# A change to a kernel

A Trainium2 kernel in raw Bass. Each change is traced through the code before it is run; then its result is given, and at the end why.

## The inputs

From the reference program:

~~~python
D_MODEL = 2048
BATCH = 1
SEQ = 256
DEPTH = 2
MIX_WIDTH = 2048
CONV_WIDTH = 1024
CONV_KERNEL = 31
MOBA_HEADS = 8
MOBA_HEAD_DIM = 128
MOBA_WIDTH = MOBA_HEADS * MOBA_HEAD_DIM
MOBA_BLOCK = 256
MOBA_TOPK = 3
MOBA_QCHUNK = 32
EVEN_IN = 3 * CONV_WIDTH + 4 * MOBA_WIDTH
DSA_HEADS = 16
DSA_HEAD_DIM = 128
DSA_WIDTH = DSA_HEADS * DSA_HEAD_DIM
Q_LORA = 512
KV_LORA = 256
IDX_HEADS = 16
IDX_DIM = 64
DSA_TOPK_MAX = 256
DSA_QCHUNK = 128
ODD_IN = Q_LORA + KV_LORA + IDX_DIM + IDX_HEADS + DSA_WIDTH
N_EVEN = (DEPTH + 1) // 2
N_ODD = DEPTH // 2
EPS = 1e-6
CHUNK = 64
N_MIXERS = 3
DA_HEAD_DIM = 128
DA_HEADS = D_MODEL // (2 * DA_HEAD_DIM)
DA_VALUE_DIM = 2 * DA_HEAD_DIM
Q_BLOCK = 128
S5_GROUP = 16
S5_GROUPS = D_MODEL // S5_GROUP
S5_STATE = 64
S5_DT_MIN = 0.001
S5_DT_MAX = 0.1
RET_QK_DIM = 256
RET_HEADS = D_MODEL // RET_QK_DIM
RET_V_DIM = 2 * RET_QK_DIM
ROPE_BASE = 10000.0
D_FF = 4 * D_MODEL
N_A = (DEPTH + N_MIXERS - 1) // N_MIXERS
N_C = DEPTH // N_MIXERS
def setup_inputs(seed=0):
    out = dict(first_inputs(seed))
    for name, value in second_inputs(seed + 1).items():
        if name != "x":
            out[name + "_2"] = value
    return out
def setup_inputs(seed=0):
    import zlib
    import numpy as np
    out = dict(_drawn_inputs(seed))
    spreads = {}
    factors = {'even_norm': 6.215,
     'even_b_glu': 7.424,
     'even_b_dw': 4.061,
     'even_conv_ln_g': 6.694,
     'even_conv_ln_b': 7.648,
     'even_b_pw': 4.753,
     'odd_norm': 3.673,
     'odd_q_norm': 5.036,
     'odd_kv_norm': 8.0,
     'odd_ik_ln_g': 5.045,
     'odd_ik_ln_b': 5.931,
     'norm_mlp_2': 2.677,
     'norm_final_2': 7.773,
     'a_subln_2': 3.842,
     'b_a_re_2': 64.0,
     'b_a_im_2': 35.128,
     'b_log_dt_2': 40.256,
     'b_b_re_2': 49.576,
     'b_b_im_2': 49.48,
     'b_c_re_2': 50.024,
     'b_c_im_2': 48.88}
    for name, (base, spread) in spreads.items():
        noise = np.random.default_rng([zlib.crc32(name.encode()), seed]).standard_normal(out[name].shape)
        drawn = base * np.exp(spread * noise) if base else spread * noise
        out[name] = jnp.asarray(drawn.astype(out[name].dtype))
    for name, factor in factors.items():
        out[name] = (out[name] * factor).astype(out[name].dtype)
    return out
~~~

## The kernel

This version passes the check below. Parts that the changes do not touch are left out, as marked.

~~~python
from contextlib import ExitStack
import itertools
import math
import numpy as np
import concourse.bass as bass
from concourse import mybir
ALU = mybir.AluOpType
ACT = mybir.ActivationFunctionType
AX = mybir.AxisListType
F32 = mybir.dt.float32
F32R = mybir.dt.float32r
I32 = mybir.dt.int32
# ... lines 13 to 15 left out
RS = 4
# ... lines 17 to 27 left out
NCOLS = _n
# ... lines 29 to 34 left out
    def up(self, key, by=1):
        self.n += by
        self.at[key] = self.n
        return self.sem, by
# ... lines 39 to 46 left out
def build_program(nc, t):
    top = ExitStack()
    signals = []
    def sb(name, shape, dt=F32, ctx=top):
        return ctx.enter_context(nc.sbuf_tensor(name, shape, dt))
    def sig(name):
        signals.append(Signal(top.enter_context(nc.semaphore(f"s_{name}"))))
        return signals[-1]
    RAW = sb("RAW", [128, NR, 2048])
    ctx = ExitStack()
# ... lines 57 to 64 stand in the diff
    WL = sb("WL", [128, RS, 1024], F32R, ctx)
    ctx.close()
    ctx = ExitStack()
    sb("pad_rd", [128, RS * 1024 - 1280], ctx=ctx)
    RD = [sb("RD2", [128, 2, 4, 160], ctx=ctx)]
    ctx.close()
    sb("places_wl", [128, RS, 1024])
    X = sb("X", [128, 2, D])
    sb("pad_a1", [128, 112])
    ctx = ExitStack()
    A1h = sb("A1h", [128, 16, 256], F32R, ctx)
    A1l = sb("A1l", [128, 16, 256], F32R, ctx)
    ctx.close()
    HT = sb("HT", [128, 16, 256])
    US = sb("US", [128, 64, 64])
    GU = US[:, :, :].rearrange("p (a b) c -> p a (b c)", b=4)
    CV = sb("CV", [128, 640])
    CID = sb("CID", [128, 256])
    ST = sb("ST", [128, 64])
    NS = sb("NS", [128, 64])
    DG = sb("DG", [128, 256])
    RB = sb("RB", [128, 256])
    G = [top.enter_context(nc.psum_tensor(f"G{i}", [128, 512], F32)) for i in range(4)]
    TB = [top.enter_context(nc.psum_tensor(f"T{i}", [128, 512], F32)) for i in range(4)]
    PARITY = CV[:, NCOLS:NCOLS + 2]
# ... lines 90 to 94 left out
    ctx = ExitStack()
# ... lines 96 to 115 left out
    ctx = ExitStack()
# ... lines 117 to 131 left out
    CQ, IK, IKT, IQ = zv(0, 2, 512), zv(1024, 2, 128), zv(1280, 256), zv(1536, 8, 256)
# ... lines 133 to 136 left out
    ctx = ExitStack()
# ... lines 138 to 155 left out
    TC = sb("TC", [128, 64, 64], ctx=ctxs)
    TS = sb("TS", [128, 64, 64], ctx=ctxs)
    LAM = sb("LAM", [128, 2, 8, 64], ctx=ctxs)
# ... lines 159 to 163 left out
    TCF, TSF = (t.rearrange("p a b -> p (a b)") for t in (TC[:, :, :], TS[:, :, :]))
    BR = [TCF[:, 1024 * i:1024 * i + 1024] for i in range(2)]
# ... lines 166 to 172 left out
    CDQ = [VAR5[:, 512 * i:512 * i + 512].rearrange("p (a b) -> p a b", b=128) for i in range(2)]
# ... lines 174 to 178 left out
    MAG = M4[:, :]
# ... lines 180 to 185 stand in the diff
        B = [(sb(f"Bh{i}0", [128, 8, 256], F32R, ctx), sb(f"Bl{i}0", [128, 8, 256], F32R, ctx))]
        RE = [sb(f"RE{i}{j}", [128, 512], ctx=ctx) for j in range(2)]
        SQ = [sb(f"SQ{i}{j}", [128, 512], ctx=ctx) for j in range(2)]
        B.append((sb(f"Bh{i}1", [128, 8, 256], F32R, ctx), sb(f"Bl{i}1", [128, 8, 256], F32R, ctx)))
        return [b[0] for b in B], [b[1] for b in B], RE, SQ
    ctx = ExitStack()
    MLP = [mlp_memory(0, ctx)]
    ctx.close()
# ... lines 194 to 204 stand in the diff
    A3h = sb("A3h", [128, 16, 256], F32R, ctx)
# ... lines 206 to 212 left out
    def col(name, i=0, n=1):
        return CV[:, COLS[name] + i:COLS[name] + i + n]
    def pairs(ap):
        return ap.rearrange("p (a b) -> p a b", b=256)
    chunks, SHAPE, first_chunk, STEPS, G_of = [], {}, {}, {}, {}
    turn = itertools.cycle((0, 2))
# ... lines 219 to 221 left out
        first_chunk[tag], STEPS[tag] = len(chunks), steps
# ... lines 223 to 228 left out
        first_chunk[tag] = len(chunks)
# ... lines 230 to 266 left out
    def mlp_weights(l):
        w1, w2 = t["mlp_w1_2"][l], t["mlp_w2_2"][l]
        for s in range(9):
# ... lines 270 to 272 left out
            if s > 0:
# ... lines 274 to 279 stand in the diff
    mlp_weights(1)
    halves = [(c, h) for c, ch in enumerate(chunks) if ch[2] for h in range(2)]
    half_of = {ch: n for n, ch in enumerate(halves)}
    def first_half(tag):
        return half_of[first_chunk[tag], 0]
    def last_half(tag):
        return first_half(tag) + SHAPE[tag][0] // 2 - 1
# ... lines 287 to 300 left out
    c_mk, c_kg, c_io, c_par = sig("c_mk"), sig("c_kg"), sig("c_io"), sig("c_par")
    raw_b, raw_c = [sig(f"raw_b{i}") for i in range(2)], [sig(f"raw_c{i}") for i in range(2)]
# ... lines 303 to 305 left out
    n_h = sig("n_h")
# ... lines 307 to 332 left out
    p_gen = sig("p_gen")
    sp_w, sp_r = sig("sp_w"), sig("sp_r")
    c_t, c_c = sig("c_t"), sig("c_c")
# ... lines 336 to 344 stand in the diff
    wt_t, wt_c = sig("wt_t"), sig("wt_c")
    f_mm, f_c = sig("f_mm"), sig("f_c")
# ... lines 347 to 349 left out
    scan = sig("scan")
    x_rot = sig("x_rot")
    x_sum = sig("x_sum")
    fd_mm = sig("fd_mm")
    y_mm = sig("y_mm")
    y_sum = sig("y_sum")
    gelu = sig("gelu")
    g_hi = sig("g_hi")
    g_low = sig("g_low")
# ... lines 359 to 361 left out
    def by_phase(b, m, j):
# ... lines 363 to 368 stand in the diff
        return (x_up if tag[:2] == "gg" else ev_d)[tag, 1]
    def head_out(h):
        return raw_read[first_chunk[f"uv{h // 8}"]] if h % 8 == 7 else o_t["o", h]
    def taken(tag, i):
        if tag == "s5_y":
            return y_sum[14 + i]
        if tag == "s5_w":
            return wt_c[15]
        return ev_a[tag, i] if (tag, i) in ev_a.at else ev_d[tag, i]
    FIRST = (("sq", 0), None, ("sq", 1), ("turn", 4), ("turn", 5), ("turn", 6), ("turn", 7), ("sq", 2), ("sq", 3),
             ("scale", 0), ("rows", 0))
    HEADS_E = [s for h in range(9) for s in ((("scores", h),) if h < 8 else ()) +
               ((("turn", h - 1), ("pv", h - 1)) if h else ())]
# ... lines 382 to 392 stand in the diff
        def step(n):
            for _ in range(n):
                next(side[0], None)
        def beside(steps):
            side[0] = itertools.chain(side[0], steps)
        def finish():
            for _ in side[0]:
                pass
        def mm(out, lhsT, rhs, start, stop):
            return e.matmul(out, lhsT, rhs, start=start, stop=stop, skip_group_check=True)
        def gemm(tag, Ah, Al, ready=None, soon=None):
            kts, N, fm, order = SHAPE[tag]
            B, pair = G_of[tag], G.index(G_of[tag][0]) // 2
            for i in range(2):
                if pair in on_pair:
                    e.wait_ge(*taken(on_pair[pair], i))
            on_pair[pair] = tag
            seen = 0
            for h in range(kts // 2):
                n = next(half)
                e.wait_ge(*w_lo[n])
                for j in range(2):
                    kt = order[h // 2] + 2 * (h % 2) + j
# ... lines 416 to 429 left out
                    else:
                        for i in range(2):
                            o = B[i][:, 0:N]
                            tk = slice(128 * i, 128 * i + 128)
# ... lines 434 to 451 left out
        def norm_block(ph, blk, tag):
            yield
            for p in (2 * blk, 2 * blk + 1):
                e.wait_ge(*x_ready(tag))
                norm_turn(ph, p)
                yield
# ... lines 458 to 468 left out
        for blk in range(2):
# ... lines 470 to 696 left out
        def outputs_a(i):
# ... lines 698 to 703 left out
            for h in hs:
# ... lines 705 to 713 left out
                mm(T[:, 256:512], pT[:, 256:384], v1, False, True).then_inc(*pv_mm.up(("a", h)))
# ... lines 715 to 725 left out
        for i in range(4):
# ... lines 727 to 730 left out
            gemm(f"av{i}", A1h, A1l)
            finish()
            beside(outputs_a(i))
        def ao_ready(kt):
            if kt % 2 == 0:
                e.wait_ge(*o_l["a", kt // 2])
        for i in range(4):
# ... lines 738 to 744 stand in the diff
                    for i in range(2):
                        gemm(f"m{l}u{s}{i}", Ah, Al, None if s or i else a_ready(f"m{l}"))
                if s > 0:
                    o = (s - 1) % 2
                    for i in range(4):
                        gemm(f"m{l}d{s - 1}{i}", Bh[o], Bl[o],
# ... lines 751 to 756 stand in the diff
                if n in C_STEPS:
                    q = C_STEPS.index(n)
                    e.wait_ge(*p_gen["cd", q])
                    if q:
                        e.wait_ge(*c_c[q - 1])
                    for i in range(2):
                        for c in range(4):
# ... lines 764 to 771 stand in the diff
                e.wait_ge(*wt_c[a - 1])
            else:
                for i in range(2):
                    e.wait_ge(*taken(on_pair[1], i))
            for i in range(2):
                for m in range(4):
# ... lines 778 to 786 stand in the diff
            tk.then_inc(*f_mm.up(a))
        def drive(a):
            T = TB[a % 2]
            e.wait_ge(*wt_c[a])
            e.wait_ge(*u_sc[a])
            if a >= 2:
                e.wait_ge(*b_rot[a - 2])
            for i in range(2):
                for m in range(4):
                    tk = mm(T[:, 256 * i + 64 * m:256 * i + 64 * m + 64], WT[a % 2][:, i, m, :], US[:, 4 * a + m, :],
                            True, True)
# ... lines 798 to 804 stand in the diff
        def readout(a):
# ... lines 806 to 831 stand in the diff
        mlp(1, A3h, A3l, None)
    def act(e):
        half, split, limit, side = itertools.count(), [0], [BEFORE_OO], [iter(())]
        def step(n):
            for _ in range(n):
                next(side[0], None)
        def beside(steps):
            side[0] = itertools.chain(side[0], steps)
# ... lines 840 to 842 left out
        def fn(out, in_, func, scale=1.0, bias=0.0):
            return e.activation(out, in_, func, scale=scale, bias=bias)
        def copy(out, in_, scale=1.0):
            return e.activation(out, in_, ACT.Copy, scale=scale, bias=0.0)
        def summed(out, in_, func, total, bias=0.0):
            return e.activation(out, in_, func, scale=1.0, bias=bias, accum_out=total)
        def split_next():
            n = split[0]
            split[0] += 1
            c, h = halves[n]
            N = chunks[c][1][1]
            if h == 0:
                e.wait_ge(*w_in[c % NR][c])
            if n >= RS:
                e.wait_ge(*w_read[n - RS])
            copy(WH[:, n % RS, 0:2 * N], RAW[:, c % NR, h * 2 * N:(h + 1) * 2 * N]).then_inc(*w_hi.up(n))
        def gemm(tag, soon=None):
            for h in range(SHAPE[tag][0] // 2):
                n = next(half)
                while split[0] < min(n + RS, limit[0], len(halves)):
                    split_next()
                if soon is not None and h == 1:
                    soon()
                step(STEPS[tag])
        def norm_high(ph, p, Ah, gains):
            T = pairs(TB[2 + p % 2][:, :])
            e.wait_ge(*n_t[ph, p])
            if ph == "s":
# ... lines 871 to 873 left out
                a.then_inc(*n_h.up((ph, p)))
                return
            copy(Ah[:, 2 * p, :], T[:, 0, :], gains(2 * p))
            copy(Ah[:, 2 * p + 1, :], T[:, 1, :], gains(2 * p + 1)).then_inc(*n_h.up((ph, p)))
        def squares(ph, blk, *ready):
            for w in ready:
                e.wait_ge(*w)
            for i in range(2):
                if blk:
# ... lines 883 to 891 stand in the diff
                    yield
        def root(tmp, m, key):
            e.wait_ge(*d_step[key, "mean"])
            fn(tmp, m, ACT.Sqrt).then_inc(*a_step.up((key, "root")))
        def exps(p, st, key):
# ... lines 897 to 905 left out
        def take_fm(tag, dst, c0):
            for i in range(2):
                e.wait_ge(*whole_bank(tag, i))
                copy(dst[:, c0 + 2 * i:c0 + 2 * i + 2, :], pairs(G_of[tag][i][:, :])).then_inc(*ev_a.up((tag, i)))
        def take_tm(tag, dst, n0, ready):
            for i in range(2):
# ... lines 912 to 914 left out
                copy(dst[:, i, n0:n0 + 512], G_of[tag][i][:, :], RC[i]).then_inc(*ev_a.up((tag, i)))
# ... lines 916 to 926 left out
        for blk in range(2):
# ... lines 928 to 1098 left out
        limit[0] = BEFORE_UV
# ... lines 1100 to 1168 left out
        def mlp_gain(l):
            return lambda k: col("norm_mlp", 16 * l + k)
        for i in range(4):
            gemm(f"ao{i}")
# ... lines 1173 to 1179 stand in the diff
                    for nb in range(2):
                        tag = f"m{l}u{s}{nb}"
                        gemm(tag)
                        for i in range(2):
                            k = 4 * nb + 2 * i
                            e.wait_ge(*whole_bank(tag, i))
                            if s or nb:
                                e.wait_ge(*(ev_d[f"m{l}u{s}0", i] if nb else ev_d[f"m{l}u{s - 1}1", i]))
                            fn(pairs(RE[i][:, :]), pairs(G_of[tag][i][:, :]), ACT.Relu).then_inc(*m_relu.up((tag, i)))
                            e.wait_ge(*ev_d[tag, i])
                            if s >= 2:
                                e.wait_ge(*w_read[last_half(f"m{l}d{s - 2}3")])
                            copy(Bh[s % 2][:, k:k + 2, :], pairs(SQ[i][:, :])).then_inc(*m_h.up((l, s, k // 2)))
                if s > 0:
# ... lines 1194 to 1205 stand in the diff
                if n - 8 in C_STEPS:
                    q = C_STEPS.index(n - 8)
                    e.wait_ge(*c_t[q])
                    if q:
                        e.wait_ge(*p_gen["r", 4 * q - 1])
                    for i in range(2):
                        T = TB[2 + i][:, :].rearrange("p (a b) -> p a b", b=32)
                        copy(CTM[i], T)
                        copy(CTD[i][0:64], T[0:64, :, 0:16])
                        a = copy(CTD[i][64:128], T[64:128, :, 16:32])
                    a.then_inc(*c_c.up(q))
                if n in T_STEPS:
                    yield from tables(T_STEPS.index(n))
                yield
        def tables(q):
            k, v = TS[:, 16 * q:16 * q + 16, :], TC[:, 16 * q:16 * q + 16, :]
            e.wait_ge(*t_arg[q, 0])
            e.activation(k, v, ACT.Copy, scale=1.0, bias=MAGIC).then_inc(*t_tab.up((q, 0)))
            e.wait_ge(*t_tab[q, 0])
            e.activation(k, k, ACT.Copy, scale=1.0, bias=-MAGIC).then_inc(*t_tab.up((q, 1)))
# ... lines 1226 to 1232 left out
                e.wait_ge(*d_step["hpi"])
# ... lines 1234 to 1241 stand in the diff
                e.wait_ge(*b_mm[a - 2])
            for i in range(2):
                c = copy(WT[a % 2][:, i, :, :], G[2 + i][:, :].rearrange("p (a b) -> p a b", b=128))
            c.then_inc(*wt_c.up(a))
        def within(a):
            e.wait_ge(*f_mm[a])
            if a >= 2:
# ... lines 1249 to 1261 stand in the diff
                o = GU[32 * m:32 * m + 32, 4 * q:4 * q + 4, :].rearrange("p a (k j) -> p a j k", j=4)[:, :, j, :]
                g = fn(o, YS[q % 2][32 * j:32 * j + 32, :, m, :], ACT.Gelu_apprx_tanh)
            g.then_inc(*gelu.up((q, m)))
# ... lines 1265 to 1285 stand in the diff
        e.wait_ge(*gelu[3, 3])
        e.dma_start(GR2[:, :], t["final2_row"]).then_inc(*c_row2.up("c", 16))
        for b in range(4):
            gemm(f"gl{b}")
            for i in range(2):
                e.wait_ge(*whole_bank(f"gl{b}", i))
                if b:
                    e.wait_ge(*x_up[f"gg{b - 1}", i])
                copy(VL[i][:, :], G_of[f"gl{b}"][i][:, :]).then_inc(*ev_a.up((f"gl{b}", i)))
# ... lines 1295 to 1303 left out
        for k, i in ((0, 0), (0, 1), (1, 0), (2, 0)):
            xs = X[:, i, 512 * k:512 * k + 512]
            e.wait_ge(*gain[k, i])
            copy(xs, xs, RC[i]).then_inc(*fin_a.up((k, i)))
    def dve(e):
        half, split, limit, side = itertools.count(), [0], [BEFORE_OO], [iter(())]
# ... lines 1310 to 1312 left out
        def beside(steps):
            side[0] = itertools.chain(side[0], steps)
# ... lines 1315 to 1317 left out
        def tt(out, a, b, op):
            return e.tensor_tensor(out, a, b, op)
# ... lines 1320 to 1328 left out
        def split_next():
            n = split[0]
            split[0] += 1
            c, h = halves[n]
            N = chunks[c][1][1]
            hi = WH[:, n % RS, 0:2 * N].bitcast(F32)
            e.wait_ge(*w_hi[n])
            tt(WL[:, n % RS, 0:2 * N], RAW[:, c % NR, h * 2 * N:(h + 1) * 2 * N], hi, ALU.subtract).then_inc(*w_lo.up(n))
        def gemm(tag, soon=None):
            for h in range(SHAPE[tag][0] // 2):
                n = next(half)
                while split[0] < min(n + RS, limit[0], len(halves)):
                    split_next()
                if soon is not None and h == 1:
                    soon()
                step(STEPS[tag])
# ... lines 1345 to 1351 left out
        def norm_block(ph, blk, Ah, Al, gains):
            yield
            for p in (2 * blk, 2 * blk + 1):
                if Al is not None:
                    norm_low(ph, p, Ah, Al, gains)
                yield
# ... lines 1358 to 1396 left out
        def accumulate(tag, n0, scale=None):
# ... lines 1398 to 1408 left out
        for blk in range(2):
# ... lines 1410 to 1644 left out
        limit[0] = BEFORE_UV
# ... lines 1646 to 1743 left out
        def mlp(l, ph, Ah, Al, gains, after=None):
            Bh, Bl, RE, SQ = MLP[l]
            for s in range(9):
                if s < 8:
                    for nb in range(2):
                        tag = f"m{l}u{s}{nb}"
                        gemm(tag)
                        for i in range(2):
                            k, R, S = 4 * nb + 2 * i, pairs(RE[i][:, :]), pairs(SQ[i][:, :])
                            e.wait_ge(*m_relu[tag, i])
                            if s or nb:
                                e.wait_ge(*m_l[(l, s, i) if nb else (l, s - 1, 2 + i)])
                            stt(S, pairs(G_of[tag][i][:, :]), 0.0, R, ALU.max, ALU.mult).then_inc(*ev_d.up((tag, i)))
                            e.wait_ge(*m_h[l, s, k // 2])
                            low(Bl[s % 2][:, k:k + 2, :], S, Bh[s % 2][:, k:k + 2, :]).then_inc(*m_l.up((l, s, k // 2)))
                if s > 0:
                    for i in range(4):
                        gemm(f"m{l}d{s - 1}{i}")
                        accumulate(f"m{l}d{s - 1}{i}", 512 * i, R2)
                        if s == 8:
                            beside(norm_block(ph, i, Ah, Al, gains) if after is None else after(i))
            finish()
            norm_scale(ph, 3)
        def exp_parts(z, out1, outm1):
            zc, k, kk, rr, p = aw[2:7]
            then(ts(zc, z, -87.3, 88.0, ALU.max, ALU.min))
            then(ts(k, zc, 1.4426950408889634, MAGIC, ALU.mult, ALU.add))
# ... lines 1771 to 1781 stand in the diff
            then(e.tensor_copy(kk, WI.bitcast(F32)))
            then(tt(p, p, kk, ALU.mult))
            if outm1 is not None:
# ... lines 1785 to 1788 left out
        def s5_params():
            LR, LI = col("a_re", 0, 64), col("a_im", 0, 64)
            dt, th, zr, em = aw[0], aw[1], aw[7], aw[8]
            yield from exp_parts(col("log_dt", 0, 64), dt, None)
            then(tt(zr, LR, dt, ALU.mult))
            yield from exp_parts(zr, MAG, em)
            then(tt(th, LI, dt, ALU.mult))
# ... lines 1796 to 1801 stand in the diff
            then(ts(f, f, 3.14159, -3.14159, ALU.min, ALU.max))
# ... lines 1803 to 1807 left out
            then(tt(t1, s2, s2, ALU.mult))
# ... lines 1809 to 1818 stand in the diff
            then(tt(cre, cre, den, ALU.mult))
            yield
            then(tt(cim, ni, LR, ALU.mult))
# ... lines 1822 to 1827 stand in the diff
            for i, (p, q, op) in enumerate(((B0, B1, ALU.subtract), (B1, B0, ALU.add))):
                for h in range(2):
# ... lines 1830 to 1836 stand in the diff
            e.memset(pw[0][0], 1.0)
# ... lines 1838 to 1843 stand in the diff
                then(tt(pw[n][0], pw[n][0], t1, ALU.subtract))
# ... lines 1845 to 1851 stand in the diff
            then(tt(M4[:, :], M4[:, :], M4[:, :], ALU.mult), "m4")
            then(ts(FQ, FQ, 4.0, None, ALU.mult), "fq4")
            yield
            for m in range(4):
                for j in range(4):
# ... lines 1857 to 1891 stand in the diff
            tt(W[:, 0, :], W[:, 0, :], Zz[:, 1, :], ALU.add).then_inc(*b_sum.up(a))
            e.wait_ge(*b_sum[a])
            e.wait_ge(*mg[a])
            for i in range(2):
# ... lines 1896 to 1903 stand in the diff
            q = a // 4
            e.wait_ge(*y_mm[a])
# ... lines 1906 to 1908 left out
            tt(YS[q % 2][:, a % 4, :, :], G[a % 2][:, 0:256].rearrange("p (a b) -> p a b", b=64), DU[a % 2],
               ALU.add).then_inc(*y_sum.up(a))
        def low_tiles(q):
            k = slice(4 * q, 4 * q + 4)
            e.wait_ge(*g_hi[q])
            tt(A1l[:, k, :], GU[:, k, :], A1h[:, k, :].bitcast(F32), ALU.subtract).then_inc(*g_low.up(q))
# ... lines 1915 to 1921 left out
        for a in range(18):
            if a >= 2:
                output(a - 2)
            if a < 16:
# ... lines 1926 to 1934 stand in the diff
            gemm(f"gl{b}")
# ... lines 1936 to 1944 left out
        def gains(k):
# ... lines 1946 to 1963 left out
    def pool(e):
# ... lines 1965 to 1976 left out
        for i in range(2):
            e.dma_start(BR[i], t["s5_b"][i]).then_inc(*raw_b[i].up("c", 16))
        def tt(out, a, b, op):
            return e.tensor_tensor(out, a, b, op)
        def products(x, y, at, m0):
# ... lines 1982 to 1987 left out
            tt(TP[3], y, lam[0], ALU.mult).then_inc(*p_gen.up("p"))
            e.wait_ge(*p_gen["p"])
        def sums(out, ops):
            for g in range(2):
                ps, cs = slice(64 * g, 64 * g + 64), slice(16 * g, 16 * g + 16)
                for i in range(2):
# ... lines 1994 to 1999 stand in the diff
        e.memset(KEEP[:, 0:1], 0.0).then_inc(*zeros.up("keep"))
        e.wait_ge(*d_step["lam5"])
        for a in range(16):
            m = slice(4 * a, 4 * a + 4)
            if a:
                e.wait_ge(*p_gen["w", a - 1])
# ... lines 2006 to 2008 left out
            sums(STW, (ALU.subtract, ALU.add)).then_inc(*p_gen.up(("w", a)))
            e.wait_ge(*p_gen["w", a])
            e.dma_start(SPW[a], STW).then_inc(*sp_w.up(a, 16))
            if a == 0:
# ... lines 2013 to 2029 stand in the diff
                e.wait_ge(*c_c[q])
                if q < 3:
                    masked(q + 1)
            if a:
                e.wait_ge(*p_gen["r", a - 1])
            else:
                e.wait_ge(*p_gen["w", 15])
# ... lines 2037 to 2041 left out
            sums(STR[:, :, :, 32:160], (ALU.add, ALU.subtract)).then_inc(*p_gen.up(("r", a)))
            e.wait_ge(*p_gen["r", a])
            e.dma_start(SPR[a], STR).then_inc(*sp_r.up(a, 16))
# ... lines 2045 to 2051 left out
        for q in range(4):
            m = slice(16 * q, 16 * q + 16)
            e.wait_ge(*t_tab[q, 1])
            tt(TS[:, m, :], TC[:, m, :], TS[:, m, :], ALU.subtract).then_inc(*t_arg.up((q, 1)))
        e.wait_ge(*w_read[last_half("m0d63")])
        e.wait_ge(*m_l[0, 7, 3])
        for i in range(2):
# ... lines 2059 to 2065 stand in the diff
                e.wait_ge(*y_sum[a - 2])
            tt(DU[a % 2], US[:, m, :], DST[:, m].unsqueeze(2).to_broadcast([128, 4, 64]), ALU.mult).then_inc(*du.up(a))
            if a >= 2:
                e.wait_ge(*scan[a - 2])
# ... lines 2070 to 2073 left out
        for a in range(16):
# ... lines 2075 to 2083 stand in the diff
        def load(c):
# ... lines 2085 to 2093 left out
        def matrices(a):
            if a < 2:
                e.wait_ge(*w_read[last_half("m0d63")])
# ... lines 2097 to 2116 stand in the diff
        for k in (3, 0, 1, 2):
# ... lines 2118 to 2128 left out
    def _(eng):
        sp(eng)
    @block.gpsimd
    def _(eng):
        pool(eng)
    @block.scalar
    def _(eng):
        act(eng)
    @block.vector
    def _(eng):
        dve(eng)
    @block.tensor
    def _(eng):
# ... lines 2142 to 2195 left out
~~~

## The check

Each version is built for the chip and then run in the instruction-level simulator with its race detector on. The run must end, and the outputs must be finite and agree with the reference within bounds. A version can fail by a data race, a semaphore race, a deadlock, NaN or inf, wrong values, a read of memory that it has not written, or a refusal by the build. The simulator fills memory that was never written with NaN and refuses most reads of bytes that still belong to an earlier tile.

## Change 1, to the kernel above

~~~diff
--- before.py
+++ after.py
@@ -57,8 +57,8 @@
     WH = sb("WH", [128, RS, 1024], F32R, ctx)
     ctx.close()
     ctx = ExitStack()
-    WT = [sb(f"WT{i}", [128, 2, 4, 128], ctx=ctx) for i in range(2)]
-    WW = [sb(f"WW{i}", [128, 2, 256], ctx=ctx) for i in range(2)]
+    sb("pad_wt", [128, (RS - 1) * 1024], ctx=ctx)
+    WT = [sb("WT1", [128, 2, 4, 128], ctx=ctx)]
     ctx.close()
     sb("places_wh", [128, RS, 1024])
     ctx = ExitStack()
@@ -180,6 +180,7 @@
     FQ = ST[:, :]
     iota = CV[:, COLS["w_dw"]:COLS["w_dw"] + 64]
     HPI = NS[:, 20:21]
+    WT = [LAM[:, :, :, :].rearrange("p a b c -> p (a b c)").rearrange("p (a b c) -> p a b c", a=2, b=4)] + WT
     SPW = nc.dram_tensor("s5_w", (16, 128, 2, 4, 128), F32, kind="Internal").ap()
     SPR = nc.dram_tensor("s5_r", (16, 128, 2, 4, 160), F32, kind="Internal").ap()
     def mlp_memory(i, ctx):
@@ -194,11 +195,9 @@
     ctx = ExitStack()
     WB = [sb(f"WB{i}", [128, 2, 4, 128], ctx=ctx) for i in range(2)]
     FD = [sb(f"FD{i}", [128, 4, 128], ctx=ctx) for i in range(2)]
-    sb("pad_wb", [128, 512], ctx=ctx)
-    RD = [sb(f"RD{i}", [128, 2, 4, 160], ctx=ctx) for i in range(2)] + RD
+    RD = [sb(f"RD{i}", [128, 2, 4, 160], ctx=ctx) for i in range(2)] + RD + [sb("RD3", [128, 2, 4, 160], ctx=ctx)]
     ZZ = [sb(f"ZZ{i}", [128, 2, 256], ctx=ctx) for i in range(2)]
     XX = [sb(f"XX{i}", [128, 2, 2, 256], ctx=ctx) for i in range(2)]
-    XS = [sb(f"XS{i}", [128, 2, 4, 64], ctx=ctx) for i in range(2)]
     ctx.close()
     ctxs.close()
     ctx = ExitStack()
@@ -274,6 +273,7 @@
                 for i in range(4):
                     weights(f"m{l}d{s - 1}{i}", w2[1024 * (s - 1):1024 * s], 1024, 512 * i, steps=1)
     mlp_weights(0)
+    next(turn)
     for i in range(4):
         weights(f"gl{i}", t["b_w_glu_2"][0], 2048, 512 * i, steps=1)
         weights(f"gg{i}", t["b_w_glu_2"][0], 2048, 2048 + 512 * i, steps=1)
@@ -336,9 +336,8 @@
     t_arg = sig("t_arg")
     t_tab = sig("t_tab")
     w_back = [sig(f"w_back{i}") for i in range(2)]
-    r_back = [sig(f"r_back{i}") for i in range(3)]
-    stack = sig("stack")
-    stack3 = sig("stack3")
+    r_back = [sig(f"r_back{i}") for i in range(4)]
+    stack = [sig(f"stack{i}") for i in range(4)]
     u_sc = sig("u_sc")
     du = sig("du")
     mg = sig("mg")
@@ -363,6 +362,8 @@
         return HT[32 * m:32 * m + 32, 4 * b:4 * b + 4, 64 * j:64 * j + 64]
     def stacked(b, m, j):
         return US[32 * j:32 * j + 32, 16 * b + m:16 * b + 16:4, :]
+    def block_bank(a):
+        return G[a] if a < 2 else TB[2 + a % 2]
     def whole_bank(tag, i):
         return w_read[last_half(tag)] if i else bank0[tag]
     def x_ready(tag):
@@ -382,11 +383,11 @@
     LN_E = (("mean", 0), ("center", 0), ("center", 4), ("var", 0), ("out", 0), ("split", 0), ("out", 4), ("split", 4))
     PREP_O = ("cq", "ckv", "turn_cq", "ik", "turn_ckv", "turn_ik")
     TOP_O = [(s, i) for i in range(2) for s in (0, 2, 4, 6, "marks")] + [("mask", 0), ("mask", 1)]
-    C_STEPS = (92, 115, 138, 161)
-    T_STEPS = (200, 201, 202, 203)
+    C_STEPS = (96, 132, 156, 180)
+    T_STEPS = (219, 220, 221, 222)
     HEADS_O = [[(k, r - k) for k in (4, 3, 2, 1, 0) if 0 <= r - k < 16] for r in range(20)]
-    RESCALE = (("dots", 0), None, ("x", 0), None, ("sq", 0), ("x", 1), ("sq", 1), ("x", 2), ("sq", 2), ("x", 3),
-               ("sq", 3), ("exps", 0), ("scale", 0), None, ("rows", 0))
+    RESCALE = (("x", 0), ("sq", 0), ("x", 1), ("sq", 1), ("x", 2), ("sq", 2), ("x", 3), ("sq", 3), ("dots", 0), None,
+               ("exps", 0), ("scale", 0), None, ("rows", 0))
     BEFORE_OO, BEFORE_UV, BEFORE_GL = first_half("oo0"), first_half("oo0") + 6, first_half("gl0")
     def pe(e):
         half, side, on_pair = itertools.count(), [iter(())], {}
@@ -738,7 +739,7 @@
             gemm(f"ao{i}", A2ha, A2la, None if i else ao_ready)
             beside(norm_block("m0", i, f"ao{i}"))
         finish()
-        def mlp(l, Ah, Al, ph):
+        def mlp(l, Ah, Al, ph, last=None):
             Bh, Bl = MLP[l][0:2]
             for s in range(9):
                 if s < 8:
@@ -751,6 +752,8 @@
                              None if i else (lambda kt, s=s: kt % 2 or e.wait_ge(*m_l[l, s - 1, kt // 2])))
                         if s == 8 and ph is not None:
                             beside(norm_block(ph, i, f"m{l}d7{i}"))
+            if last is not None:
+                last()
             finish()
         def turn_c():
             for n in range(C_STEPS[3] + 1):
@@ -764,8 +767,6 @@
                             m = e.transpose(TB[2 + i][:, 128 * c:128 * c + 128], CDQ[i][:, c, :], IDENT)
                     m.then_inc(*c_t.up(q))
                 yield
-        beside(turn_c())
-        mlp(0, A1h, A1l, "s")
         def turn_w(a):
             e.wait_ge(*w_back[a % 2][a])
             if a:
@@ -778,9 +779,13 @@
                     tk = e.transpose(G[2 + i][:, 128 * m:128 * m + 128], WB[a % 2][:, i, m, :], IDENT)
             tk.then_inc(*wt_t.up(a))
         def within(a):
-            T, W, R = TB[2 + a % 2], WB[a % 2], RD[a % 3]
-            e.wait_ge(*r_back[a % 3][a])
-            e.wait_ge(*(f_c[a - 2] if a >= 2 else n_h["s", 6 + a]))
+            T, W, R = block_bank(a), WB[a % 2], RD[a % 4]
+            e.wait_ge(*w_back[a % 2][a])
+            e.wait_ge(*r_back[a % 4][a])
+            if a < 2:
+                e.wait_ge(*taken(on_pair[0], a))
+            else:
+                e.wait_ge(*(n_h["s", 4 + a] if a < 4 else f_c[a - 2]))
             for m in range(4):
                 for i in range(2):
                     tk = mm(T[0:32, 128 * m:128 * m + 128], W[:, i, m, 96:128], R[:, i, m, 0:128], i == 0, i == 1)
@@ -798,7 +803,8 @@
             tk.then_inc(*b_mm.up(a))
         def feed(a):
             e.wait_ge(*f_c[a])
-            e.wait_ge(*(y_sum[a - 2] if a >= 2 else taken(on_pair[0], a)))
+            if a >= 2:
+                e.wait_ge(*y_sum[a - 2])
             for m in range(4):
                 tk = mm(G[a % 2][:, 64 * m:64 * m + 64], FD[a % 2][:, m, :], US[:, 4 * a + m, :], m == 0, False)
             tk.then_inc(*fd_mm.up(a))
@@ -806,26 +812,30 @@
             e.wait_ge(*x_sum[a])
             for m in range(4):
                 for i in range(2):
-                    tk = mm(G[a % 2][:, 64 * m + 1:64 * m + 64], RD[a % 3][:, i, m, 32:160], XS[a % 2][:, i, m, 0:63],
+                    tk = mm(G[a % 2][:, 64 * m + 1:64 * m + 64], RD[a % 4][:, i, m, 32:160], ZZ[a % 2][:, i, 64 * m:64 * m + 63],
                             False, i == 1)
             tk.then_inc(*y_mm.up(a))
+        def first_blocks():
+            within(0)
+            within(1)
+        beside(turn_c())
+        mlp(0, A1h, A1l, "s", first_blocks)
         turn_w(0)
-        within(0)
         rows("s", TB[1])
-        for a in range(17):
-            if a < 16:
-                drive(a)
-            if a < 15:
+        turn_w(1)
+        for a in range(16):
+            drive(a)
+            if 1 <= a < 15:
                 turn_w(a + 1)
-            if a < 16:
-                feed(a)
-            if a < 15:
+            feed(a)
+            if 1 <= a < 15:
                 within(a + 1)
             if a:
                 readout(a - 1)
         on_pair[0], on_pair[1] = "s5_y", "s5_w"
         for i in range(4):
-            gemm(f"gl{i}", A1h, A1l, None if i else (lambda kt: kt % 4 or e.wait_ge(*g_low[kt // 4])))
+            gemm(f"gl{i}", A1h, A1l, None if i else (lambda kt: kt % 4 or e.wait_ge(*g_low[kt // 4])),
+                 None if i else (lambda: readout(15)))
             gemm(f"gg{i}", A1h, A1l)
             beside(norm_block("m1", i, f"gg{i}"))
         finish()
@@ -883,9 +893,11 @@
                     e.wait_ge(*n_sq[ph, blk - 1, i])
                 summed(TB[i][:, 0:512], X[:, i, 512 * blk:512 * blk + 512], ACT.Square,
                        NS[:, 4 * i + blk:4 * i + blk + 1]).then_inc(*n_sq.up((ph, blk, i)))
-        def norm_block(ph, blk, tag, Ah, gains):
+        def norm_block(ph, blk, tag, Ah, gains, between=None):
             squares(ph, blk, x_ready(tag))
             yield
+            if between is not None:
+                between()
             if Ah is not None:
                 for p in (2 * blk, 2 * blk + 1):
                     norm_high(ph, p, Ah, gains)
@@ -1173,7 +1185,7 @@
             beside(norm_block("m0", i, f"ao{i}", A1h, mlp_gain(0)))
         finish()
         root(NS[:, 10:12], NS[:, 8:10], "m0")
-        def mlp(l, ph, Ah, gains):
+        def mlp(l, ph, Ah, gains, last=None):
             Bh, Bl, RE, SQ = MLP[l]
             for s in range(9):
                 if s < 8:
@@ -1194,12 +1206,13 @@
                     for i in range(4):
                         gemm(f"m{l}d{s - 1}{i}")
                         if s == 8:
-                            beside(norm_block(ph, i, f"m{l}d7{i}", Ah, gains))
+                            beside(norm_block(ph, i, f"m{l}d7{i}", Ah, gains, last if i == 3 else None))
             finish()
-            root(NS[:, 10:12], NS[:, 8:10], ph)
+            if last is None:
+                root(NS[:, 10:12], NS[:, 8:10], ph)
         def params():
             for n in range(T_STEPS[3] + 1):
-                if n == 10:
+                if n == 22:
                     e.wait_ge(*d_step["fq"])
                     fn(aw[4], aw[3], ACT.Sin)
                     fn(aw[5], aw[3], ACT.Sin, 0.5).then_inc(*a_step.up("sin"))
@@ -1234,8 +1247,6 @@
             fn(k, k, ACT.Sin, 2 * math.pi * (1 - 2e-7))
             yield
             fn(v, v, ACT.Sin, -2 * math.pi, HPI).then_inc(*t_tab.up((q, 3)))
-        beside(params())
-        mlp(0, "s", HT, lambda k: col("norm_mix", 16 + k))
         def turned(a):
             e.wait_ge(*wt_t[a])
             if a >= 2:
@@ -1249,13 +1260,10 @@
                 e.wait_ge(*fd_mm[a - 2])
             elif a == 0:
                 e.wait_ge(*zeros["fd"])
+            T = block_bank(a)[0:32, :].rearrange("p (a b) -> p a b", b=128)
             for j in range(4):
-                c = copy(FD[a % 2][32 * j:32 * j + 32, :, 32 * j:128],
-                         TB[2 + a % 2][0:32, :].rearrange("p (a b) -> p a b", b=128)[:, :, 0:128 - 32 * j])
+                c = copy(FD[a % 2][32 * j:32 * j + 32, :, 32 * j:128], T[:, :, 0:128 - 32 * j])
             c.then_inc(*f_c.up(a))
-        def stack_last(m, j):
-            e.wait_ge(*n_h["s", 7])
-            copy(stacked(3, m, j), by_phase(3, m, j)).then_inc(*stack3.up((m, j)))
         def gelus(q, m):
             e.wait_ge(*y_sum[4 * q + 3])
             for j in range(4):
@@ -1265,21 +1273,27 @@
             if m == 3:
                 e.wait_ge(*gelu[q, 3])
                 copy(A1h[:, 4 * q:4 * q + 4, :], GU[:, 4 * q:4 * q + 4, :]).then_inc(*g_hi.up(q))
-        turned(0)
-        within(0)
+        def first_matrices():
+            root(NS[:, 10:12], NS[:, 8:10], "s")
+            turned(0)
+            within(0)
+        beside(params())
+        mlp(0, "s", HT, lambda k: col("norm_mix", 16 + k), first_matrices)
+        turned(1)
+        within(1)
         for a in range(17):
-            if a < 15:
+            if 1 <= a < 15:
                 turned(a + 1)
                 within(a + 1)
-            if a < 8:
-                stack_last(a // 2, 2 * (a % 2))
-                stack_last(a // 2, 2 * (a % 2) + 1)
+            if a == 12:
+                limit[0] = first_half("gl0") + 2
+                for _ in range(2):
+                    split_next()
             if a >= 5:
                 gelus((a - 5) // 4, (a - 5) % 4)
         limit[0] = len(halves)
         e.wait_ge(*fd_mm[15])
-        e.wait_ge(*scan[15])
-        for _ in range(RS):
+        for _ in range(RS - 2):
             split_next()
         for m in range(4):
             gelus(3, m)
@@ -1771,11 +1785,12 @@
             then(ts(k, k, -MAGIC, None, ALU.add))
             then(stt(rr, k, -0.693145751953125, zc, ALU.mult, ALU.add))
             then(stt(rr, k, -1.4286068203094172e-06, rr, ALU.mult, ALU.add))
+            yield
             then(ts(p, rr, 1.0 / 40320, 1.0 / 5040, ALU.mult, ALU.add))
             for f in (720, 120, 24, 6, 2, 1):
                 then(tt(p, p, rr, ALU.mult))
                 then(ts(p, p, 1.0 / f, None, ALU.add))
-                if f == 24:
+                if f in (120, 6, 1):
                     yield
             then(tt(p, p, rr, ALU.mult))
             then(ts(WI, k, 127.0, 8388608.0, ALU.add, ALU.mult))
@@ -1796,6 +1811,7 @@
             k, f = aw[2], aw[3]
             then(ts(k, th, 1.0 / (2 * math.pi), MAGIC, ALU.mult, ALU.add))
             then(ts(k, k, -MAGIC, None, ALU.add))
+            yield
             then(stt(f, k, -6.28125, th, ALU.mult, ALU.add))
             then(stt(f, k, -0.0019350051879882812, f, ALU.mult, ALU.add))
             then(stt(f, k, -3.019916050561733e-07, f, ALU.mult, ALU.add))
@@ -1809,10 +1825,12 @@
             then(tt(t1, t1, MAG, ALU.mult))
             then(stt(nr, t1, -2.0, em, ALU.mult, ALU.add))
             then(tt(ni, MAG, s1, ALU.mult))
+            yield
             then(tt(den, LR, LR, ALU.mult))
             then(tt(t1, LI, LI, ALU.mult))
             then(tt(den, den, t1, ALU.add))
             then(e.reciprocal(den, den))
+            yield
             then(tt(cre, nr, LR, ALU.mult))
             then(tt(t1, ni, LI, ALU.mult))
             then(tt(cre, cre, t1, ALU.add))
@@ -1822,6 +1840,7 @@
             then(tt(t1, nr, LI, ALU.mult))
             then(tt(cim, cim, t1, ALU.subtract))
             then(tt(cim, cim, den, ALU.mult))
+            yield
             e.wait_ge(*raw_b[0]["c"])
             e.wait_ge(*raw_b[1]["c"])
             B0, B1 = (b.rearrange("p (a b) -> p a b", b=16) for b in BR)
@@ -1830,7 +1849,9 @@
                     hs = slice(32 * h, 32 * h + 32)
                     cr, ci = (v[:, hs].unsqueeze(2).to_broadcast([128, 32, 16]) for v in (cre, cim))
                     tt(T1, p[:, hs, :], cr, ALU.mult)
+                    yield
                     then(tt(T2, q[:, hs, :], ci, ALU.mult))
+                    yield
                     then(tt(BB[i][:, hs, :], T1, T2, op), "bb")
                     yield
             pw = [(LAM[:, 0, n, :], LAM[:, 1, n, :]) for n in (3, 4, 5, 6, 7)]
@@ -1838,6 +1859,7 @@
             e.memset(pw[0][1], 0.0)
             then(ts(pw[1][0], nr, 1.0, None, ALU.add))
             then(e.tensor_copy(pw[1][1], ni))
+            yield
             for n, (x, y) in ((2, (1, 1)), (3, (2, 1)), (4, (2, 2))):
                 then(tt(t1, pw[x][1], pw[y][1], ALU.mult))
                 then(tt(pw[n][0], pw[x][0], pw[y][0], ALU.mult))
@@ -1845,7 +1867,7 @@
                 then(tt(t1, pw[x][0], pw[y][1], ALU.mult))
                 then(tt(pw[n][1], pw[x][1], pw[y][0], ALU.mult))
                 then(tt(pw[n][1], pw[n][1], t1, ALU.add))
-            yield
+                yield
             for n in range(3):
                 e.tensor_copy(LAM[:, :, n, :], LAM[:, :, 6 - n, :]).then_inc(*d_step.up("lam5"))
             then(tt(M4[:, :], M4[:, :], M4[:, :], ALU.mult))
@@ -1857,35 +1879,23 @@
                     e.tensor_copy(DST[32 * j:32 * j + 32, m:64:4], col("b_d", 0, 16)[32 * m:32 * m + 32, :]).then_inc(
                         *d_step.up("dst"))
                     yield
-        def every_other():
-            for _ in s5_params():
-                yield
-                yield
-        beside(every_other())
-        def stacks(b):
-            yield
-            yield
-            if b == 3:
-                return
-            for h in range(2):
-                e.wait_ge(*n_h["s", 2 * b + 1])
-                for m in (2 * h, 2 * h + 1):
-                    for j in range(4):
-                        c = e.tensor_copy(stacked(b, m, j), by_phase(b, m, j))
-                c.then_inc(*stack.up(b))
-                yield
+        def params():
+            for _ in range(6):
+                yield
+            yield from s5_params()
+        beside(params())
         e.memset(HPI, math.pi / 2).then_inc(*d_step.up("hpi"))
-        mlp(0, "s", None, None, None, stacks)
+        mlp(0, "s", None, None, None, lambda b: ())
         def rot(v, a):
             return v[:, 4 * a:4 * a + 4, :].rearrange("p a b -> p (a b)").unsqueeze(1).to_broadcast([128, 2, 256])
         def chain(a):
-            n, B, W, Zz = a % 2, pairs(TB[a % 2][:, :]), WW[a % 2], ZZ[a % 2]
+            n, B, W, Zz = a % 2, pairs(TB[a % 2][:, :]), XX[a % 2][:, 0, :, :], ZZ[a % 2]
             e.wait_ge(*b_mm[a])
             if a >= 2:
-                e.wait_ge(*scan[a - 2])
-            tt(W[:, :, :], B, rot(TC, a), ALU.mult)
+                e.wait_ge(*x_sum[a - 2])
+            tt(W, B, rot(TC, a), ALU.mult)
             if a >= 2:
-                e.wait_ge(*x_rot[a - 2])
+                e.wait_ge(*y_mm[a - 2])
             tt(Zz[:, :, :], B, rot(TS, a), ALU.mult).then_inc(*b_rot.up(a))
             e.wait_ge(*b_rot[a])
             tt(W[:, 1, :], W[:, 1, :], Zz[:, 0, :], ALU.subtract)
@@ -1896,8 +1906,6 @@
                 d = e.tensor_tensor_scan(Zz[:, i, :], MG[n], W[:, i, :], 0.0, ALU.mult, ALU.add)
             d.then_inc(*scan.up(a))
             e.wait_ge(*scan[a])
-            if a >= 2:
-                e.wait_ge(*x_sum[a - 2])
             tt(XX[n][:, 0, :, :], Zz[:, :, :], rot(TC, a), ALU.mult)
             tt(XX[n][:, 1, :, :], Zz[:, :, :], rot(TS, a), ALU.mult).then_inc(*x_rot.up(a))
         def output(a):
@@ -1926,9 +1934,12 @@
                 chain(a)
             if a in (9, 13, 17):
                 low_tiles((a - 9) // 4)
+            if a in (14, 15):
+                limit[0] = first_half("gl0") + 2
+                split_next()
             if a == 16:
                 limit[0] = len(halves)
-                for _ in range(RS):
+                for _ in range(RS - 2):
                     split_next()
         low_tiles(3)
         for b in range(4):
@@ -1994,6 +2005,14 @@
                     d = tt(out[ps, i, :, :].rearrange("p a (b c) -> p a b c", c=32)[:, :, :, cs],
                            TP[2 * i][ps], TP[2 * i + 1][ps], ops[i])
             return d
+        def masked(q):
+            for i in range(2):
+                e.wait_ge(*raw_c[i]["c"])
+                v = BR[i].rearrange("p (a b) -> p a b", b=64)[:, 4 * q:4 * q + 4, :]
+                for g in range(2):
+                    d = e.tensor_scalar(CDQ[i][:, :, 64 * g:64 * g + 64], v, PARITY[:, g:g + 1], 1.0 - 2 * i,
+                                        ALU.mult, ALU.mult)
+            d.then_inc(*p_gen.up(("cd", q)))
         e.memset(STW, 0.0).then_inc(*zeros.up("st"))
         e.memset(KEEP[:, :], 1.0).then_inc(*zeros.up("st"))
         e.wait_ge(*zeros["st"])
@@ -2013,17 +2032,10 @@
                 for i in range(2):
                     e.dma_start(BR[i], t["s5_c"][i]).then_inc(*raw_c[i].up("c", 16))
                 e.memset(STR, 0.0).then_inc(*zeros.up("str"))
-        e.wait_ge(*c_par["c"])
+            if a == 4:
+                e.wait_ge(*c_par["c"])
+                masked(0)
         e.wait_ge(*zeros["str"])
-        def masked(q):
-            for i in range(2):
-                e.wait_ge(*raw_c[i]["c"])
-                v = BR[i].rearrange("p (a b) -> p a b", b=64)[:, 4 * q:4 * q + 4, :]
-                for g in range(2):
-                    d = e.tensor_scalar(CDQ[i][:, :, 64 * g:64 * g + 64], v, PARITY[:, g:g + 1], 1.0 - 2 * i,
-                                        ALU.mult, ALU.mult)
-            d.then_inc(*p_gen.up(("cd", q)))
-        masked(0)
         for a in range(16):
             q, m = a // 4, slice(4 * (a % 4), 4 * (a % 4) + 4)
             if a % 4 == 0:
@@ -2059,7 +2071,7 @@
             e.memset(FD[i][:, :, :], 0.0).then_inc(*zeros.up("fd"))
         def inputs(a):
             m = slice(4 * a, 4 * a + 4)
-            e.wait_ge(*(stack3[3, 3] if a >= 12 else stack[a // 4]))
+            e.wait_ge(*stack[a // 4][3, 3])
             tt(US[:, m, :], US[:, m, :], RBS[:, :].unsqueeze(1).to_broadcast([128, 4, 64]), ALU.mult).then_inc(*u_sc.up(a))
             e.wait_ge(*u_sc[a])
             if a >= 2:
@@ -2075,9 +2087,7 @@
             if a < 15:
                 inputs(a + 1)
             e.wait_ge(*x_rot[a])
-            if a >= 2:
-                e.wait_ge(*y_mm[a - 2])
-            x, z = XS[a % 2], XX[a % 2][:, :, :, :].rearrange("p i h (a b) -> p i h a b", b=64)
+            x, z = ZZ[a % 2][:, :, :].rearrange("p i (a b) -> p i a b", b=64), XX[a % 2][:, :, :, :].rearrange("p i h (a b) -> p i h a b", b=64)
             tt(x[:, 0, :, :], z[:, 0, 0], z[:, 1, 1], ALU.subtract)
             tt(x[:, 1, :, :], z[:, 0, 1], z[:, 1, 0], ALU.add).then_inc(*x_sum.up(a))
     def sp(e):
@@ -2097,20 +2107,37 @@
                 e.wait_ge(*m_l[0, 7, 3])
             else:
                 e.wait_ge(*f_mm[a - 2])
+                e.wait_ge(*wt_t[a - 2])
             e.wait_ge(*sp_w[a])
             e.dma_start(WB[a % 2][:, :, :, :], SPW[a]).then_inc(*w_back[a % 2].up(a, 16))
-            if a >= 3:
-                e.wait_ge(*y_mm[a - 3])
+            if a >= 4:
+                e.wait_ge(*y_mm[a - 4])
             elif a == 2:
                 e.wait_ge(*w_read[last_half("m0d73")])
             e.wait_ge(*sp_r[a])
-            e.dma_start(RD[a % 3][:, :, :, :], SPR[a]).then_inc(*r_back[a % 3].up(a, 16))
+            e.dma_start(RD[a % 4][:, :, :, :], SPR[a]).then_inc(*r_back[a % 4].up(a, 16))
+        def stacks(b):
+            e.wait_ge(*n_h["s", 2 * b + 1])
+            for m in range(4):
+                for j in range(4):
+                    e.dma_start(stacked(b, m, j), by_phase(b, m, j)).then_inc(*stack[b].up((m, j), 16))
         for c in range(2, len(chunks)):
             if c == first_chunk["gl0"]:
-                for a in range(2):
+                matrices(0)
+                matrices(1)
+                stacks(0)
+                stacks(1)
+            if c == first_chunk["gl0"] + 1:
+                stacks(2)
+            if c == first_chunk["gl0"] + 2:
+                stacks(3)
+                for a in range(2, 6):
+                    matrices(a)
+            if c == first_chunk["gl0"] + 3:
+                for a in range(6, 10):
                     matrices(a)
             if c == first_chunk["gg0"]:
-                for a in range(2, 16):
+                for a in range(10, 16):
                     matrices(a)
             load(c)
         ov = t["out"][0].rearrange("(i p) n -> p i n", p=128)
~~~

### Trace

1. The hunks in order:
   - `WT1` sits behind `(RS - 1) * 1024` pad words in the WH region. `WW` goes, and `WT[0]` becomes a view of `LAM`.
   - The block area drops `pad_wb` and `XS`, and gains `RD3`.
   - `next(turn)` shifts the pairs of `gl`/`gg`.
   - `r_back` has four semaphores and `stack` four. `stack3` goes.
   - `block_bank` puts blocks 0 and 1 in G[0] and G[1]. C_STEPS, T_STEPS and RESCALE change.
   - PE: `first_blocks` runs before `finish()`, `readout(15)` moves into `gl0`, and `readout` reads ZZ.
   - ACT: `first_matrices` runs inside norm block 3, the Sin step moves 10 to 22, and two splits go early.
   - DVE: new yields, six idle steps, W in XX, early splits.
   - Pool: `masked(0)` moves to a == 4, and x is written to ZZ.
   - SP: `stacks` as DMAs, and `matrices` spread over four chunks.

2. Sizes of the aliases. `LAM` is [2, 8, 64] = 1024 words, and a WT is 2·4·128 = 1024. WH is 4096 words, so WT1 covers 3072 to 4095, which is slot 3. RD2 starts at 4096 − 1280 = 2816 in WL, inside slots 2 and 3.

3. Block area against MLP[0]. MLP: B[0] 0–4095, RE 4096–5119, SQ 5120–6143, B[1] 6144–10239. New: WB 0–2047, FD 2048–3071, RD0 3072–4351, RD1 4352–5631, RD3 5632–6911, ZZ 6912–7935, XX 7936–9983. The area ends 256 words below the old 10240. `matrices(0)` waits `w_read[last_half("m0d63")]` (B[0] free) and `m_l[0, 7, 3]` (RE and SQ free). RD3 touches B[1]. It is written at a = 3, after the a == 2 wait on `m0d73` in the same SP program. ZZ and XX are first written after `b_mm[0]`. No overlap in time.

4. Does `WT[0]` land in LAM while Pool still reads powers? `turned(0)` is in `between`, chained behind `params()`. `params` calls `tables(q)`, which waits `t_arg[q, 0]`. The producer of that signal is in lines left out. The printed Pool program has the `r` loop first and the (q, 1) half after it, and tables overwrite the TC and BR space that the loop used. On the printed evidence the powers are finished with, though the deciding line is not shown.

5. Cycle through `first_matrices`? ACT: squares 3, root, `turned(0)` (needs `wt_t[0]`), `within(0)`, then `norm_high` 6 and 7. PE: `within(0)`, `within(1)`, `finish()` with turns 6 and 7, `turn_w(0)`. Turns 6 and 7 reuse TB[2] and TB[3], whose readers `norm_high` 4 and 5 precede block 3 on ACT. Root needs DVE's mean. DVE reaches `norm_scale(ph, 3)` after its own `finish()`, and `lambda b: ()` adds no waits. SP gives matrices 0 and 1 before `stacks(0)`. No cycle.

6. Banks. `within(0)` waits `taken(on_pair[0], 0)` and writes G[0]; ACT copies it and raises `f_c[0]`; `feed(0)` waits for that. Block 1 does the same in G[1]. Block 2 uses TB[2] after `n_h["s", 6]`, block 3 TB[3] after `n_h["s", 7]`, block 4 TB[2] after `f_c[2]`. `turn_w(1)` waits `wt_c[0]`. No two engines share a bank unordered.

7. Matrices ring. a = 2 waits `f_mm[0]` and `wt_t[0]`, both reads of WB[0], now that `within` runs first. a = 4 reuses RD[0] after `y_mm[0]`. At PE trip a, `within(a+1)` needs `y_mm[a-3]`, given by `readout(a-3)` in trip a−2. Middle trip 7: matrices(8) needs `y_mm[4]`, from trip 5. Last: matrices(15) needs `y_mm[11]`, from trip 12. Each `w_back` and `r_back` semaphore has one transfer in flight, since the next is issued after PE has consumed the last.

8. `stacks(b)`: sixteen DMAs on `stack[b]` by 16 each. The only waiter asks for `[3, 3]` = 256, the full total. The Trainium skill warns about partial counts with a shared semaphore; this wait needs every completion. HT and US hold the old A1h and A1l. `n_h["s", 2b+1]` follows PE's turns, which follow all up-projections. `gelus(0, 3)` rewrites HT tiles 0–3 only after `y_sum[3]`, which needs `stack[0]` complete.

9. ZZ and XX reuse. `chain(a)` writes W into XX[n][:, 0] after `x_sum[a-2]`, Pool's read. It writes Zz after `y_mm[a-2]`, PE's read. Scan reads W, and `scan[a]` is waited before XX[:, 0] is overwritten. Pool writes ZZ after `x_rot[a]`, DVE's last read. The view (a b) with b = 64 matches `64 * m:64 * m + 63`. `readout(a-2)` is in trip a−1, ahead of `drive(a)`. Closed.

10. Early splits. ACT at a == 12 and DVE at 14 and 15 handle halves gl0+0 and +1, one chunk, loaded after `stacks(1)`. They must fall in slots 0 and 1, because WT1 is in slot 3 and RD2 in 2–3. Whether `first_half("gl0")` is a multiple of 4 depends on lists left out. Halves +2 and +3: ACT waits `fd_mm[15]`, which PE issues after `drive(15)`, and matmuls complete in program order by the Trainium skill's page on TensorE. DVE has passed `output(14)`, hence `y_mm[14]`, RD2's last reader.

11. `readout(15)` inside gl0. `next(turn)` should put gl0 on G[2], G[3] under "s5_w", waiting `wt_c[15]`; gg0 then waits `y_sum[14]` and `y_sum[15]` for pair 0. Were gl0 on pair 0, it would wait `y_sum[15]` before its own readout and hang. All of m0 takes 16 + 32 tags, an even count, so parity rests on unseen tags. The inserted toggle fits only the good case.

12. Sin handshake. DVE blocks for "sin" in its side steps and ACT supplies it at step 22. New yields before it: 6 idle, 4 per `exp_parts` twice, one after k, giving 15 plus unseen ones. The old doubling put it at 2·(2+h) with ACT at 10. If a tag advances eight steps, h = 1 would already have hung, so h is at least 2. ACT at 22 splits half 25 and waits `w_read[21]`, so DVE must have split 21, meaning it stands at 18 or later. h = 3 gives exactly 18 and passes; h = 2 gives 17 and would hang. A yield at the end of each `exp_parts` and one after "fq" give 3, which also makes the old point exactly 10. That is tight but consistent.

13. Other steps. Cosine transposes: ACT copies at 188, before the relu of m0u7x that PE's last down-projections need, so TB[2] and TB[3] are free for the "s" turns. `masked(0)` at a == 4 writes CDQ in VAR5; whether VAR5 shares bytes with live data is left out. RESCALE order is shared, and its bodies are left out.

14. Weighing. No printed line breaks ordering, layout or legality. The riskiest new access is ACT's write of WT[0] over LAM, closed as far as shown by the chain behind `tables`. Remaining doubt is the Sin distance, the slot parity and VAR5. A pass is the forecast.

Verdict before the run: it passes the check (chance of passing: 77 in 100).

### Result

The version passed the check. It also gave the right result on a Trainium2 chip.

## Why change 1 passed

A near version failed with a data race:

~~~text
RaceCondition: Single-core race (core 0)
WRITE(WB1) without proper synchronization with prior op READ(WB1) which is PE instruction #12312, but this WRITE is only synchronized with PE instructions through #12309. The current op is SDMA packets on HWDGE queue of SP (qSPDynamicHW) engines 0,1,2,3,4,5,6,7,8,9,10,11,12,13,14,15 (#392 on engine 0).
Prior Instruction I-24595 :  PE Matmult wait:S[s_wt_c]>=1 out=[dt.float32@G2_set:[[512, 128], [1, 128]]] in=[dt.float32@CID_set:[[256, 128], [1, 128]], dt.float32@WB1_set:[[1024, 128], [1, 128]]] start_tensor_calc=True stop_tensor_calc=True is_transpose=True tile_size=(128, 128) tile_position=(0, 0) 
[cut]
~~~

From that version to this one:

~~~diff
--- before.py
+++ after.py
@@ -2108,4 +2108,5 @@
             else:
                 e.wait_ge(*f_mm[a - 2])
+                e.wait_ge(*wt_t[a - 2])
             e.wait_ge(*sp_w[a])
             e.dma_start(WB[a % 2][:, :, :, :], SPW[a]).then_inc(*w_back[a % 2].up(a, 16))
~~~

The tightest place is reuse of `WB` by `matrices(a)`. Block a's matrix is read twice on PE: by `turn_w(a)`, which raises `wt_t`, and by `within(a)`, which raises `f_mm`. In the kernel before the change, `turn_w` always ran ahead of `within`, and PE matmuls complete in program order (the Trainium skill's TensorE page), so `f_mm[a - 2]` covered both reads. Now `first_blocks` runs `within(0)` and `within(1)` ahead of `turn_w(0)` and `turn_w(1)`, so for those blocks `f_mm` says nothing about the transposes.

`e.wait_ge(*wt_t[a - 2])` restores the cover: `matrices(2)` waits for `turn_w(0)` and `matrices(3)` for `turn_w(1)`. From block 2 on, `turn_w(a + 1)` again stands before `within(a + 1)`.

The near version lacks only that line. Its message names an SP-queue write of `WB1` against a PE transpose reading `WB1` into `G2` after `wt_c>=1`. That is `turn_w(1)`, whose wait is `wt_c[0]`; the write is therefore `matrices(3)`. Which wait gave the cover through #12309 is not pinned. The rule, that a DMA may overwrite a buffer only after its last reader, is shown by code and message together.

The trace in hindsight. The forecast was right. Step 7 decided it: it names `f_mm[0]` and `wt_t[0]` as "both reads of WB[0], now that `within` runs first". It spells out only a = 2; the near version's message is the a = 3 case on `WB1`.

No step's reasoning on order or layout is false, but step 13 misnames the "Cosine transposes": `turn_c` transposes `CDQ`, which `masked` fills from the loaded `s5_c`, not a cosine table. Recounted: the block area ends at word 9983, 256 below 10240; `stack[b]` reaches 256; m0 takes 48 tags; the printed yields before Sin are 15.

Steps 4, 10, 11, 12 and 13 rested on left-out lines, and step 12's three extra yields and eight steps per tag were guesses. The pass settles for the simulator that the `LAM` alias, slot parity, pair parity, Sin handshake and `VAR5` do no harm; it does not confirm the guessed counts.

To carry over. When a change moves one of two readers of a buffer ahead of the other, recheck each refill that waited only on the reader that used to be last, block by block for the blocks whose order changed.
